# A change to a kernel

A Trainium2 kernel in raw Bass. Each change is traced through the code before it is run; then its result is given, and at the end why.

## The inputs

From the reference program:

~~~python
D_MODEL = 1024
BATCH = 1
SEQ = 256
DEPTH = 1
DEC_BATCH = 8
DEC_SEQ = 1
PAST_LEN = 256
PAGE_SIZE = 128
HEAD_DIM = 64
N_HEADS = D_MODEL // HEAD_DIM
ATTN_WIDTH = N_HEADS * HEAD_DIM
ROT_DIM = HEAD_DIM // 4
ROPE_THETA = 500000.0
MOBA_BLOCK = 256
MOBA_TOPK = 3
Q_CHUNK = 64
SSM_HEAD_DIM = 64
SSM_WIDTH = D_MODEL
SSM_HEADS = SSM_WIDTH // SSM_HEAD_DIM
SSM_GROUPS = 2
D_STATE = 128
CONV_W = 4
SSD_CHUNK = 128
CONV_DIM = SSM_WIDTH + 2 * SSM_GROUPS * D_STATE
MIX_WIDTH = ATTN_WIDTH + SSM_WIDTH
IN_COLS = 3 * ATTN_WIDTH + SSM_WIDTH + CONV_DIM + SSM_HEADS
PEER_HEADS = 8
PEER_NKEYS = 128
PEER_EXPERTS = PEER_NKEYS * PEER_NKEYS
PEER_QDIM = 256
PEER_TOPK = 16
PEER_CHUNK = 256
EPS = 1e-6
NEG_INF = -1e30
kernel_name = 'hybrid_moba_ssd_peer_step'
~~~

The reference program's inputs, by name, type and shape:

~~~text
x_prompt: float32 [1, 256, 1024]
x_sample: float32 [8, 1, 1024]
cache_k: float32 [1, 20, 128, 16, 64]
cache_v: float32 [1, 20, 128, 16, 64]
page_table: int32 [8, 2]
state_conv: float32 [1, 8, 3, 1536]
state_ssm: float32 [1, 8, 16, 64, 128]
g_mix: float32 [1, 1024]
w_in: float32 [1, 1024, 5648]
conv_w: float32 [1, 4, 1536]
conv_b: float32 [1, 1536]
dt_bias: float32 [1, 16]
a_log: float32 [1, 16]
d_skip: float32 [1, 16]
g_attn: float32 [1, 1024]
g_ssd: float32 [1, 1024]
w_out: float32 [1, 2048, 1024]
g_ffn: float32 [1, 1024]
peer_wq: float32 [1, 1024, 2048]
peer_keys: float32 [1, 8, 2, 128, 128]
peer_u: float32 [1, 16384, 1024]
peer_v: float32 [1, 16384, 1024]
g_final: float32 [1024]
~~~

## The kernel

This version passes the check below. Parts that the changes do not touch are left out, as marked.

~~~python
import math
from contextlib import ExitStack
import numpy as np
import concourse.bass as bass
from concourse import mybir
ALU = mybir.AluOpType
ACT = mybir.ActivationFunctionType
F32 = mybir.dt.float32
F32R = mybir.dt.float32r
BF16 = mybir.dt.bfloat16
U32 = mybir.dt.uint32
I32 = mybir.dt.int32
AX_X = mybir.AxisListType.X
P = 128
D = 1024
KD = D // P
TP = 256
NB = 8
NT = TP + NB
TT = TP // P
TILES = TT + 1
HD = 64
NH = 16
# ... lines 24 to 29 left out
CONV_CH = 12
# ... lines 31 to 33 left out
PROJ = 4 * KD + CONV_CH
MIXC = 2 * KD
PH = 8
NKEY = 128
TOPK = 16
RING = 4
HS, NS = 4, 6
SIDE, SPAN = 4, 32
# ... lines 42 to 44 left out
N_IN, N_OUT, N_Q = PROJ, KD * MIXC // KD, 2 * PH
# ... lines 46 to 50 left out
PIECE = 4 * P
RAW = 8
HL = 4
# ... lines 54 to 63 left out
C_ID, C_ONE, C_IOTA, C_LAST, C_ROPS, C_AM, C_CM = np.cumsum([0, P, P, P, NT, NT, 3 * P]).tolist()
# ... lines 65 to 69 left out
(P_GMIX, P_CW, P_CB, P_DSK, P_GAT, P_GSSD, P_GFFN, P_GFIN, P_DTB, P_ALOG) = np.cumsum(
    [0, KD, CONV_CH * CONV_W, CONV_CH, KD, KD, KD, KD, KD, 1]).tolist()
P_ALL = P_ALOG + 1
def constants():
# ... lines 74 to 94 left out
    sel = np.zeros((NH, KD, P), np.float32)
# ... lines 96 to 99 left out
def build(nc, t):
    ctx = ExitStack()
    with ctx:
        def sb(name, shape, dt=F32, where=ctx):
            return where.enter_context(nc.sbuf_tensor(name, shape, dt))
        def ps(name, where, shape=(P, 512)):
            return where.enter_context(nc.psum_tensor(name, list(shape), F32))
# ... lines 107 to 121 left out
        cst = sb("cst", [P, C_LAST])
        par = sb("par", [P, P_ALL])
# ... lines 124 to 134 left out
            def link(*ins):
                for x in ins:
                    x.then_inc(s, 1)
                n[0] += len(ins)
                eng.wait_ge(s, n[0])
# ... lines 140 to 142 left out
            def link(*ins):
                for x in ins:
                    x.then_inc(s, 1)
                n[0] += len(ins)
                eng.wait_ge(s, base + n[0])
# ... lines 148 to 168 left out
        wdt = sb("wdt", [P, KD, NH], where=st)
# ... lines 170 to 179 left out
        with ExitStack() as early:
# ... lines 181 to 183 left out
            rstd = sb("rstd", [P, 2, NT], where=early)
        wo = sb("wo", [P, HL, 2, PIECE], F32R, where=st)
# ... lines 186 to 195 left out
        def part(flat, at, *shape):
            n = math.prod(shape)
            names = "abcde"[:len(shape)]
            flat = flat[:, at:at + n]
            if len(shape) == 1:
                return flat
            return flat.rearrange(f"p ({' '.join(names)}) -> p {' '.join(names)}", **dict(zip(names[1:], shape[1:])))
        wide = bcb[:].rearrange("p a g b n -> p (a g b n)")
        sq, sel = part(wide, 0, KD, NT), part(wide[0:NH], KD * NT, KD, P)
# ... lines 205 to 216 left out
        dtw = part(att[0:NH], 0, 6, NT)
# ... lines 218 to 226 left out
        sel6 = part(wide, KD * NT, KD, P)
# ... lines 228 to 235 left out
        tmp6, fe6 = part(flath, 3 * NB * P, KD, NB), part(flath, 3 * NB * P + KD * NB, KD, 2, NB)
        def mix_half(x, k):
            if x == 0:
                return mixr[:, k]
            return mixs[:, k - KD // 2] if KD // 2 <= k < KD else mixr[:, MIXC + k if k < KD else MIXC + k - KD // 2]
        pj = [ps(f"pj{i}", st) for i in range(2)]
        hd = [ps(f"hd{i}", st) for i in range(2)]
        swb, bcp, xbp, yb = ps("swb", st), ps("bcp", st), ps("xbp", st), ps("yb", st)
        o6_bank = [(bcp, xbp), (swb, yb)]
        out_bank = [pj[0], pj[1], bcp, xbp, swb, yb, hd[1], hd[0]]
# ... lines 246 to 254 left out
        (cst_in, par_in, wdt_in, cmx_in, sel_in, old_in, ptab_in) = map(sem, (
            "cst_in", "par_in", "wdt_in", "cmx_in", "sel_in", "old_in", "ptab_in"))
        squared, summed, var1, root1, normed, pj_copied = map(sem, ("squared", "summed", "var1", "root1", "normed", "pj_copied"))
        dt_ready, dt_a, dt_b, dt_c, dt_d, dec_in, dd_exp, te_in, te_out, acs_ready, tok_ready, tok_copied = map(sem, (
# ... lines 259 to 265 left out
        decayed, fed, st_done, ys_done = map(sem, ("decayed", "fed", "st_done", "ys_done"))
# ... lines 267 to 278 left out
        sq_c, pre_p, pre_l, pre1, xg_done, early_out = map(sem, ("sq_c", "pre_p", "pre_l", "pre1", "xg_done", "early_out"))
        sums_read, o_hi, o_lo, o_used, mix_hi, mix_lo = map(sem, (
# ... lines 281 to 286 left out
        c_own = sem("c_own")
        HALF = NB // 4
        CT = [CONV_CH - 4 + n for n in range(4)] + list(range(KD))
        def mixer_sync(sp):
            for n in range(4):
                sp.dma_start(res[:, 2 * n:2 * n + 2], t["x"][:, 2 * n:2 * n + 2]).then_inc(x_in[n], 16)
            def tile(i):
                s = i % RING
                sp.wait_ge(ring_used[s], i // RING + 1)
                sp.dma_start(ring[:, s], t["w_ring"][i].rearrange("p (a b) -> p a b", a=KD)).then_inc(ring_full[s], 16)
            def out_tile(i):
                sp.wait_ge(o_lo, 2 * (i - N_IN - RING) + 2)
                sp.dma_start(ring[:, i % RING], t["w_ring"][i].rearrange("p (a b) -> p a b", a=KD)).then_inc(ring_full[i % RING], 16)
            def state(c):
                s = c % HS
                if c >= HS:
                    sp.wait_ge(hs_out[s], 16 * (c // HS))
                    sp.wait_ge(ys_done, c - HS + 1)
# ... lines 305 to 310 left out
            def keys(u, samples=range(SIDE)):
# ... lines 312 to 314 left out
                for j in samples:
                    for g in range(NPG):
                        at = page_of(q * SIDE + j, g)
# ... lines 318 to 320 left out
            def values(n):
                q, m, g = n // (2 * NPG), n // NPG % 2, n % NPG
                if n == 1:
                    sp.wait_ge(ys_done, KD - 1)
                    for s in (1, 2):
                        sp.wait_ge(hs_out[s], 16 * (KD // HS))
                elif n == 2:
                    sp.wait_ge(pj_copied, N_IN)
                else:
                    sp.wait_ge(unit_used, {4: KU, 5: KU + 1, 6: KU + 3, 7: KU + 4}[n])
                for j in range(SIDE):
                    at = page_of(q * SIDE + j, g)
# ... lines 333 to 335 left out
            for i in range(CONV_CH):
                tile(i)
                if i == 3:
                    sp.dma_start(ptab[:], t["page_table"]).then_inc(ptab_in, 16)
                    sp.dma_start(sel, t["sel"]).then_inc(sel_in, 16)
# ... lines 341 to 350 left out
            for c in range(KD):
                for n in range(4):
                    tile(CONV_CH + 4 * c + n)
# ... lines 354 to 359 left out
                    if c == 1:
                        if n == 0:
                            sp.wait_ge(ptab_in, 16)
                            sp.wait_ge(bc_kept, 16)
                            sp.wait_ge(silu_done, CONV_CH)
# ... lines 365 to 378 left out
            tile(N_IN)
            values(2)
            tile(N_IN + 1)
            values(4)
# ... lines 383 to 392 stand in the diff
            store(sp, t["v_out"], proj[:, V0:V0 + KD])
            sp.wait_ge(h1_done, KD)
            store(sp, t["ssm_p"], h1[:])
            sp.sem_inc(early_over, 1)
            for i in range(N_IN + RING + 2, N_IN + N_OUT + RING):
                out_tile(i)
            for s in range(HS):
                sp.wait_ge(hs_out[s], 16 * (KD // HS))
            sp.wait_ge(out_done, 16 * outs[0])
            mixer_outs.append(outs[0])
# ... lines 403 to 409 stand in the diff
            pool.wait_ge(xdt_done, 1)
            for c in range(KD):
                s, g = c % HS, c * GROUPS // KD
                pool.wait_ge(bc_in, 16)
                pool.wait_ge(st_done, c)
                for h in range(HALF, NB + HALF, HALF):
                    b = slice(h - HALF, h)
# ... lines 417 to 421 left out
                for h in range(HALF, NB + HALF, HALF):
                    b = slice(h - HALF, h)
                    sums = nc.gpsimd.tensor_tensor(hs[:, s, b], hs[:, s, b], up[:, b], ALU.add)
                sums.then_inc(st_done, 1)
            def values(n):
                q, m, g = n // (2 * NPG), n // NPG % 2, n % NPG
                pool.wait_ge(unit_used, {0: KU - 2, 3: KU - 1}[n])
                for j in range(SIDE):
                    b = q * SIDE + j
# ... lines 431 to 436 left out
            for c in range(KD - 1):
# ... lines 438 to 441 left out
                nc.gpsimd.tensor_tensor(to, mix[:, c, 0:TP], mix[:, c, 0:TP], ALU.mult).then_inc(sq_c, 1)
                if c:
                    pool.wait_ge(sq_c, c + 1)
                    if c >= 2:
# ... lines 446 to 459 stand in the diff
        def mixer_tensor(pe):
            opened(pe, *ring_used)
            def tile(i):
                s = i % RING
                pe.wait_ge(ring_full[s], 16 * (i // RING) + 16)
                if i >= 2:
                    pe.wait_ge(pj_copied, i - 1)
                for k in range(KD):
                    if i == 0:
                        pe.wait_ge(xg_done, k + 1)
                    if i == 2 and k % 4 == 0:
                        pe.wait_ge(normed, k // 4 + 1)
                    mm = nc.tensor.matmul(pj[i % 2][:, 0:NT], ring[:, s, k], (xg if i < 2 else xn)[:, k], start=(k == 0), stop=(k == KD - 1))
                mm.then_inc(ring_used[s], 1)
            pe.wait_ge(picked, 2)
            flat = pick[:].rearrange("p c h -> p (c h)")
            for n in range(18):
                nc.tensor.matmul(yb[:, 0:P], flat, flat, start=True, stop=True)
            tile(0)
# ... lines 479 to 484 stand in the diff
            mm.then_inc(dt_ready, 1)
            def scores(c):
                if c == 0:
# ... lines 488 to 490 left out
                pe.wait_ge(pj_copied, CONV_CH + 4 * c + 3)
                pe.wait_ge(qk_ready, 2 * c + 2)
                for j in range(2):
                    nc.tensor.transpose(hd[j][:, 3 * P:4 * P], proj[:, V0 + c, j * P:(j + 1) * P], ident)
                for q0, q1, k1, at in ((0, P, P, 0), (P, TP, TP, P)):
                    for j in range(2):
                        r = slice(j * HD, (j + 1) * HD)
                        mm = nc.tensor.matmul(hd[j][:, at:at + k1], proj[r, Q0 + c, q0:q1], proj[r, K0 + c, 0:k1], start=True, stop=True)
                        if q0:
                            mm.then_inc(s_ready, 1)
            def turn_probs(c):
                for j in range(2):
                    pe.wait_ge(p_ready, 2 * c + j + 1)
                    for n in range(3):
                        mm = nc.tensor.transpose(hd[j][:, n * P:(n + 1) * P], sc[:, j, n * P:(n + 1) * P], ident)
                    mm.then_inc(p_turned, 1)
            def attend(c):
                for n, (k, at) in enumerate(((0, 0), (0, P), (1, P))):
                    for j in range(2):
                        r = slice(j * HD, (j + 1) * HD)
                        if n == 0:
                            pe.wait_ge(pt_copied, 2 * c + j + 1)
                        mm = nc.tensor.matmul(hd[j][r, at:at + P], vtok[:, k, r], pt[:, j, n * P:(n + 1) * P],
# ... lines 514 to 531 left out
            def mixed(c):
# ... lines 533 to 537 left out
                pe.wait_ge(h0_copied, c + 1)
                for n, k in enumerate((0, 1, 1)):
                    for j in range(2):
                        r, at = slice(j * HD, (j + 1) * HD), j * TP + k * P
# ... lines 542 to 548 stand in the diff
                    for k in range(TT):
                        for j, src in enumerate((acs, dth, dtw[:, 4])):
                            at = (k * 3 + j) * NH
                            mm = nc.tensor.transpose(yb[:, at:at + NH], src[:, k * P:(k + 1) * P], cst[0:NH, C_ID:C_ID + NH])
# ... lines 553 to 555 left out
                    for c in range(KD):
                        mm = nc.tensor.matmul(swb[:, c * 2 * NB:(c + 1) * 2 * NB], sel[:, c], dd[:].rearrange("h a b -> h (a b)"),
                                              start=True, stop=True)
                    mm.then_inc(dd_done, 1)
                if i == 7:
                    pe.wait_ge(silu_done, 4)
                    for k in range(TT):
                        for g in range(GROUPS):
                            tk = slice(k * P, (k + 1) * P)
# ... lines 565 to 569 left out
                    pe.wait_ge(dt_a, 1)
                    for n, at in enumerate((B0, B0 + 1, C0, C0 + 1)):
                        mm = nc.tensor.transpose(hd[0][0:NB, n * P:(n + 1) * P], proj[:, at, TP:NT], ident)
                    mm.then_inc(bc_ready, 1)
            def key_unit(u):
# ... lines 575 to 578 left out
                pe.wait_ge(key_full[s], 16 * SIDE * NPG * (u // SLOTS + 1))
                for x in range(2):
                    c = 2 * cc + x
                    for j in range(SIDE):
                        mm = nc.tensor.matmul(part((swb, bcp)[q][j * SPAN:j * SPAN + NH], 0, NPG, P),
                                              q6w[:, x, q * SIDE + j, NH - 2 - 2 * c:2 * NH - 2 - 2 * c],
                                              key_slots[:, s, j, :, x], start=(c == 0), stop=(c == KD - 1))
                mm.then_inc(unit_used, 1)
            for c in range(KD):
                tile(CONV_CH + 4 * c)
                expand(c)
                tile(CONV_CH + 4 * c + 1)
                if c:
                    turn_probs(c - 1)
                tile(CONV_CH + 4 * c + 2)
# ... lines 594 to 599 left out
                tile(CONV_CH + 4 * c + 3)
# ... lines 601 to 605 left out
            def turn_sample_probs():
                pe.wait_ge(exp6, NQ)
                pe.wait_ge(pj_copied, N_IN - 1)
# ... lines 609 to 612 left out
            def value_unit(n):
                q, m, g = n // (2 * NPG), n // NPG % 2, n % NPG
                if n == 0:
                    pe.wait_ge(pts_ready, 1)
                pe.wait_ge(val_full[n], 16 * SIDE)
                for j in range(SIDE):
                    mm = nc.tensor.matmul(o6_bank[q][m][j * SPAN:j * SPAN + NH], pt6[:, q, g, j * SPAN:j * SPAN + NH],
                                          val_homes[V_HOME[n]][:, j], start=(g == 0), stop=(g == NPG - 1))
                mm.then_inc(unit_used, 1)
            pe.wait_ge(qk6_ready, 1)
            pe.wait_ge(picked, 2)
            pe.wait_ge(pj_copied, N_IN)
            for c in range(KD):
                for j in range(SIDE):
                    mm = nc.tensor.matmul(pj[1][j * SPAN:j * SPAN + NH, OWN:OWN + NQ], pick[:, c], qk6[:, c, j::SIDE],
# ... lines 628 to 637 left out
            turn_sample_probs()
            pe.wait_ge(own_copied, 1)
            group_sums(1)
            pe.wait_ge(h1_done, KD)
# ... lines 642 to 648 stand in the diff
                for m in range(2):
                    if m == 1:
                        pe.wait_ge(o_lo, a + 1)
                    for k in range(4):
                        nc.tensor.matmul(out_bank[d][:, 0:NT], wo[:, a, m, k * P:(k + 1) * P], mix_half(0, KD + 4 * a + k),
                                         start=(a + m + k == 0), stop=False)
            def out_first_low(d, a):
                pe.wait_ge(mix_lo, a + 1)
                for k in range(4):
                    mm = nc.tensor.matmul(out_bank[d][:, 0:NT], wo[:, a, 0, k * P:(k + 1) * P], mix_half(1, KD + 4 * a + k),
                                          start=False, stop=False)
                mm.then_inc(o_used, 1)
            def out_half(i, d, half, start, stop, rows=(0, 1)):
                for a in rows:
                    n = 2 * (i - N_IN) + a
                    if half:
                        pe.wait_ge(mix_lo, a + 1)
                    pe.wait_ge(o_hi, n + 1)
                    for kind, (m, x) in enumerate(((0, 0), (0, 1), (1, 0))):
                        if m == 1:
                            pe.wait_ge(o_lo, n + 1)
                        for k in range(4):
                            mm = nc.tensor.matmul(out_bank[d][:, 0:NT], wo[:, n % HL, m, k * P:(k + 1) * P],
# ... lines 672 to 677 stand in the diff
                    at = c * NB + q * SIDE
                    mm = nc.tensor.matmul(hd[1][:, at:at + SIDE], v6[:, q, c * P:(c + 1) * P], row_of, start=True, stop=True)
                mm.then_inc(v6_ready, 1)
            def spread_rates():
                pe.wait_ge(fe_ready, 2 * NQ)
                pe.wait_ge(sel6_in, 16 * SIDE)
                for c in range(KD):
                    at = KD * NB + c * 2 * NB
                    mm = nc.tensor.matmul(hd[1][:, at:at + 2 * NB], sel6[:, c], fe[:].rearrange("p a b -> p (a b)"), start=True, stop=True)
                mm.then_inc(spread6, 1)
            def late_sums():
                pe.wait_ge(var_p, 1)
                pe.wait_ge(pre_l, 1)
                nc.tensor.matmul(hd[0][:, 0:NB], ones, rr[:, 3, 0:NB], start=True, stop=True).then_inc(sum_l, 1)
            pe.sem_inc(early_over, 1)
# ... lines 693 to 698 stand in the diff
                out_first_low(0, a)
            out_half(N_IN + 1, 1, 1, True, False)
            turn_probs(KD - 1)
            value_unit(5)
            attend(KD - 1)
            pe.wait_ge(v6_masked, 2)
            out_half(N_IN + 2, 2, 1, True, False)
            pe.wait_ge(o_copied, 2 * KD)
            pe.wait_ge(pre_p, KD - 2)
# ... lines 708 to 714 stand in the diff
            values(0)
# ... lines 716 to 727 stand in the diff
            out_half(N_IN + 14, 7, 1, True, False)
# ... lines 729 to 738 stand in the diff
            act.wait_ge(var1, 1)
            nc.scalar.activation(rstd[:, 0], rstd[:, 0], ACT.Sqrt).then_inc(root1, 1)
            def copy(i):
                at = CT[i] if i < CONV_CH else (Q0, K0, V0, Z0)[(i - CONV_CH) % 4] + (i - CONV_CH) // 4
                act.wait_ge(ring_used[i % RING], i // RING + 2)
                nc.scalar.copy(proj[:, at, :], pj[i % 2][:, 0:NT]).then_inc(pj_copied, 1)
            def silu(i):
                act.wait_ge(conv_done, i + 1)
                nc.scalar.activation(proj[:, CT[i], 0:TP], cv[:, i % 2], ACT.Silu, bias=par[:, P_CB + CT[i]:P_CB + CT[i] + 1]
                                     ).then_inc(silu_done, 1)
            def silu_samples(n):
                act.wait_ge(convs_done, n + 1)
                a, b = ((KD, CONV_CH), (0, KD))[n]
# ... lines 752 to 767 left out
            def probs_out(c):
                for j in range(2):
                    act.wait_ge(p_turned, 2 * c + j + 1)
                    nc.scalar.copy(pt[:, j], hd[j][:, 0:3 * P]).then_inc(pt_copied, 1)
            def attended(c):
                for j in range(2):
                    r = slice(j * HD, (j + 1) * HD)
                    act.wait_ge(o_ready, 2 * c + j + 1)
                    nc.scalar.copy(mix[r, c, 0:TP], hd[j][r, 0:TP]).then_inc(o_copied, 1)
            def copied_early(i):
# ... lines 778 to 787 stand in the diff
            act.wait_ge(dec_in, 2)
            nc.scalar.activation(dd[:, 0], dd[:, 0], ACT.Exp).then_inc(dd_exp, 1)
            act.wait_ge(te_in, TT)
            nc.scalar.activation(dtw[:, 1, 0:TP], dtw[:, 0, 0:TP], ACT.Exp).then_inc(te_out, 1)
# ... lines 792 to 800 left out
            for i in range(6, CONV_CH):
                if i == 8:
# ... lines 803 to 805 left out
                    nc.scalar.copy(brow.rearrange("b a n -> b (a n)"), hd[0][0:NB]).then_inc(bc_copied, 1)
# ... lines 807 to 815 left out
            silu(CONV_CH - 1)
# ... lines 817 to 830 left out
            def spread(c):
# ... lines 832 to 836 left out
                for j in range(2):
                    r = slice(j * HD, (j + 1) * HD)
                    nc.scalar.copy(q6w[r, c % 2, :, NH - 2 + j], proj[r, Q0 + c, TP:NT]).then_inc(q_spread, 1)
            def gates(n):
                act.wait_ge(pj_copied, CONV_CH + 16 * n + 16)
                k = slice(Z0 + 4 * n, Z0 + 4 * n + 4)
# ... lines 843 to 851 left out
            for c in range(KD):
                if c:
                    exps(c - 1)
                copy(CONV_CH + 4 * c)
# ... lines 856 to 858 left out
                copy(CONV_CH + 4 * c + 1)
# ... lines 860 to 862 left out
                copy(CONV_CH + 4 * c + 2)
# ... lines 864 to 870 left out
                copy(CONV_CH + 4 * c + 3)
# ... lines 872 to 878 left out
            def out_high(first, end):
                for n in range(first, end):
                    s = n // 2 % RING
                    act.wait_ge(ring_full[s], 16 * ((N_IN + n // 2) // RING) + 16)
                    if n >= HL:
                        act.wait_ge(o_used, n - HL + 1)
                    nc.scalar.copy(wo[:, n % HL, 0], raw_o[:, n % RAW]).then_inc(o_hi, 1)
# ... lines 886 to 895 left out
            for n in range(GROUPS):
                act.wait_ge(var_s, n + 1)
                nc.scalar.activation(tmp[:, n], tmp[:, n], ACT.Sqrt).then_inc(root_s, 1)
                if n == 0:
                    act.wait_ge(sum_s, 2)
                    out_high(0, 2)
            for n in range(2):
                act.wait_ge(mixed_s, 4 * n + 4)
                nc.scalar.copy(mixr[:, KD + 4 * n:KD + 4 * n + 4], mix[:, KD + 4 * n:KD + 4 * n + 4]).then_inc(mix_hi, 1)
            out_high(2, 4)
            act.sem_inc(early_over, 1)
            exps(KD - 1)
            out_high(4, 6)
# ... lines 909 to 912 left out
            act.wait_ge(ys_done, KD)
            nc.scalar.activation(sq_att[:, KD - 1, 0:TP], mix[:, KD - 1, 0:TP], ACT.Square).then_inc(sq_p, 1)
            out_high(6, 8)
            act.wait_ge(var_p, 1)
            nc.scalar.activation(rr[:, 0, 0:TP], rr[:, 0, 0:TP], ACT.Sqrt).then_inc(root_p, 1)
            out_high(8, 10)
            for n in range(2):
                act.wait_ge(mixed_p, 4 * n + 4)
                nc.scalar.copy(mixr[:, 4 * n:4 * n + 4, 0:TP], mix[:, 4 * n:4 * n + 4, 0:TP]).then_inc(mix_hi, 1)
# ... lines 922 to 933 stand in the diff
            def mark(ins):
                ins.then_inc(own, 1)
                count[0] += 1
                return count[0]
            def link(*ins):
                for x in ins:
                    n = mark(x)
                dve.wait_ge(own, n)
            link(nc.vector.memset(pick[:], 0.0))
            for j in range(2):
                nc.vector.memset(pick[j * HD:(j + 1) * HD].rearrange("p c h -> p (c h)")[:, j::NH + 2], 1.0).then_inc(picked, 1)
            dve.wait_ge(par_in, 16)
            for n in range(4):
                dve.wait_ge(x_in[n], 16)
                for k in (2 * n, 2 * n + 1):
                    nc.vector.tensor_scalar(xg[:, k], res[:, k], par[:, P_GMIX + k:P_GMIX + k + 1], None, ALU.mult).then_inc(xg_done, 1)
                if n:
                    dve.wait_ge(squared, n + 1)
                    link(nc.vector.tensor_tensor(sq[:, 0:2], sq[:, 0:2], sq[:, 2 * n:2 * n + 2], ALU.add))
            nc.vector.tensor_tensor(sq[:, 0], sq[:, 0], sq[:, 1], ALU.add).then_inc(pre1, 1)
            dve.wait_ge(summed, 1)
            link(nc.vector.tensor_scalar(rstd[:, 1], hd[0][:, 0:NT], 1.0 / D, EPS, ALU.mult, ALU.add))
            nc.vector.reciprocal(rstd[:, 0], rstd[:, 1]).then_inc(var1, 1)
            dve.wait_ge(root1, 1)
            def evict_early(i):
                dve.wait_ge(ring_used[i], 2)
                nc.vector.tensor_tensor(proj[:, CT[i]], pj[i][:, 0:NT], rstd[:, 0], ALU.mult).then_inc(early_out, 1)
            evict_early(0)
            def conv(i):
                c = CT[i]
                to = cv[:, i % 2]
                cw = [par[:, P_CW + c * CONV_W + j:P_CW + c * CONV_W + j + 1] for j in range(CONV_W)]
# ... lines 966 to 969 left out
                for j in (1, 2):
                    link(nc.vector.scalar_tensor_tensor(out=to[:, j:TP], in0=proj[:, c, 0:TP - j], scalar=cw[3 - j],
                                                        in1=to[:, j:TP], op0=ALU.mult, op1=ALU.add))
                nc.vector.tensor_copy(tail_p[:, c], proj[:, c, TP - 3:TP])
                nc.vector.scalar_tensor_tensor(out=to[:, 3:TP], in0=proj[:, c, 0:TP - 3], scalar=cw[0],
                                               in1=to[:, 3:TP], op0=ALU.mult, op1=ALU.add).then_inc(conv_done, 1)
            def conv_samples(n):
                a, b = ((KD, CONV_CH), (0, KD))[n]
# ... lines 978 to 980 left out
                nc.vector.tensor_copy(tail_s[:, a:b], conv_s[:, a:b, :, 1:CONV_W])
                cwb = par[:, P_CW + a * CONV_W:P_CW + b * CONV_W].rearrange("p (c w) -> p c w", w=CONV_W).unsqueeze(2).broadcast_to(
                    [P, b - a, NB, CONV_W])
                link(nc.vector.tensor_tensor(cs4[:, a:b], conv_s[:, a:b], cwb, ALU.mult))
# ... lines 985 to 1001 stand in the diff
            link(nc.vector.tensor_scalar(w, u, 1.0, None, ALU.subtract))
            link(nc.vector.tensor_tensor(w, e, w, ALU.subtract), nc.vector.reciprocal(q, u))
            link(nc.vector.tensor_tensor(w, w, q, ALU.mult))
            conv(1)
            dve.wait_ge(dt_d, 1)
            link(nc.vector.tensor_tensor(w, w, ab, ALU.add))
            link(nc.vector.scalar_tensor_tensor(out=dth[:], in0=x, scalar=0.0, in1=w, op0=ALU.max, op1=ALU.add))
            link(nc.vector.tensor_scalar(u, dth[:], par[0:NH, P_ALOG:P_ALOG + 1], -1.0, ALU.mult, ALU.mult),
# ... lines 1010 to 1012 left out
            for k in range(TT):
                link(nc.vector.tensor_tensor_scan(acs[:, k * P:(k + 1) * P], u[:, k * P:(k + 1) * P],
                                                  q[:, k * P:(k + 1) * P], 0.0, ALU.add, ALU.add))
# ... lines 1016 to 1021 left out
            nc.vector.tensor_tensor(w[:, 0:TP], ab[:, 0:TP], dth[:, 0:TP], ALU.mult).then_inc(acs_ready, 1)
# ... lines 1023 to 1028 left out
            nc.vector.tensor_copy(tokh[:].rearrange("p k j h -> p (k j h)"), yb[:, 0:TT * 3 * NH]).then_inc(tok_copied, 1)
# ... lines 1030 to 1046 left out
            for i in range(8, CONV_CH):
# ... lines 1048 to 1091 left out
            def sample_out(c):
# ... lines 1093 to 1097 left out
                nc.vector.scalar_tensor_tensor(out=mix[:, c + KD, TP:NT], in0=proj[:, c + X0, TP:NT],
                                               scalar=par[:, P_DSK + c:P_DSK + c + 1], in1=mix[:, c + KD, TP:NT],
                                               op0=ALU.mult, op1=ALU.add).then_inc(ys_done, 1)
            def rope(c, n):
                at = (Q0, K0)[n] + c
                dve.wait_ge(pj_copied, CONV_CH + 4 * c + n + 1)
# ... lines 1104 to 1110 left out
                nc.vector.tensor_tensor(proj[:, at, :], tmp[:, 0], tmp[:, 1], ALU.add).then_inc(qk_ready, 1)
            def gate(n):
                dve.wait_ge(z_done, n + 1)
                dve.wait_ge(y_done, 4 * n + 4)
                dve.wait_ge(ys_done, 4 * n + 4)
# ... lines 1116 to 1168 left out
            def sample_factors():
                dve.wait_ge(rates6, 1)
                link(nc.vector.tensor_tensor(s6[:, 7], s6[:, 2], s6[:, 4], ALU.mult))
                link(nc.vector.tensor_tensor(s6[:, 7], s6[:, 7], s6[:, 5], ALU.add))
                link(nc.vector.reciprocal(s6[:, 7], s6[:, 7]))
                link(*[nc.vector.tensor_tensor(s6[:, 4 + x], s6[:, 4 + x], s6[:, 7], ALU.mult) for x in range(2)])
                for x in range(2):
                    for q in range(NQ):
                        nc.vector.tensor_scalar(fe[:, x, q * SIDE:(q + 1) * SIDE], row_of, s6[:, 4 + x, q:q + 1], None, ALU.mult
                                                ).then_inc(fe_ready, 1)
            def ssd_scaled(n):
                dve.wait_ge(root_s, n + 1)
                for k in range(4 * n, 4 * n + 4):
                    nc.vector.scalar_tensor_tensor(out=mix[:, KD + k], in0=mix[:, KD + k], scalar=par[:, P_GSSD + k:P_GSSD + k + 1],
                                                   in1=tmp[:, n], op0=ALU.mult, op1=ALU.mult).then_inc(mixed_s, 1)
            dve.wait_ge(qk_ready, 2 * KD)
            def group_var(n):
                dve.wait_ge(sum_s, n + 1)
                nc.vector.tensor_scalar(tmp[:, n], sum_bank[n][:, 0:NT], GROUPS / D, EPS, ALU.mult, ALU.add).then_inc(sums_read, 1)
# ... lines 1188 to 1194 left out
            def mix_low(at, n, to, cols):
                dve.wait_ge(mix_hi, at)
                k = slice(4 * n, 4 * n + 4)
                return nc.vector.tensor_tensor(to[:, :, cols], mix[:, k, cols], mixr[:, k, cols].bitcast(F32), ALU.subtract)
            lows = [mixr[:, MIXC:MIXC + 4], mixs, mixr[:, MIXC + 4:MIXC + 8], mixr[:, MIXC + 8:MIXC + 12]]
            for n in (2, 3):
                mix_low(n - 1, n, lows[n], slice(0, NT)).then_inc(mix_lo, 1)
            def values_kept(q):
                dve.wait_ge(unit_used, KU + 2 * NPG * (q + 1))
                dve.wait_ge(hs_out[1 + q], 16 * (KD // HS))
                for m, bank in enumerate(o6_bank[q]):
                    nc.vector.tensor_tensor(part(v6[:, q], m * 4 * P, NH // 2, HD), part(bank, 0, NH // 2, HD),
                                            head_of[:, m * NH // 2:(m + 1) * NH // 2].unsqueeze(2).broadcast_to([P, NH // 2, HD]),
# ... lines 1208 to 1215 left out
            link(nc.vector.tensor_scalar(rr[:, 0, 0:TP], hd[0][:, 0:TP], 1.0 / D, EPS, ALU.mult, ALU.add))
            nc.vector.reciprocal(rr[:, 0, 0:TP], rr[:, 0, 0:TP]).then_inc(var_p, 1)
            values_kept(1)
            dve.wait_ge(root_p, 1)
# ... lines 1220 to 1234 stand in the diff
            link(nc.vector.tensor_tensor(tmp6, mix[:, 0:KD, TP:NT], par[:, P_GAT:P_GAT + KD].unsqueeze(2).broadcast_to([P, KD, NB]),
                                         ALU.mult))
            dve.wait_ge(sum_l, 1)
            link(nc.vector.tensor_scalar(rr[:, 0, TP:NT], hd[0][:, 0:NB], 1.0 / D, EPS, ALU.mult, ALU.add))
# ... lines 1239 to 1243 left out
            for n in (0, 1):
                mix_low(5, n, lows[n], slice(TP, NT)).then_inc(mix_lo, 1)
# ... lines 1246 to 1251 left out
        with ExitStack() as s8:
            split = sb("split", [P, 2, KD, NT], F32R, where=s8)
            acts = sb("acts", [P, NKEY, TP], where=s8)
            hl = sb("hl", [P, HL, 2, PIECE], F32R, where=s8)
# ... lines 1256 to 1267 left out
            rows8 = part(head, 0, NB, D)
            xb, prod = part(head, NB * D, 2, D), part(head, (NB + 2) * D, D)
            gfin, y10 = part(head, (NB + 3) * D, D), part(head, (NB + 4) * D, TILES, D)
            sqd = part(head, (NB + 4 + TILES) * D, D)
# ... lines 1272 to 1295 left out
            ab = view(2, TT, PH + 1, TOPK).bitcast(U32)
# ... lines 1297 to 1301 left out
            sq8, xs = part(head, 0, KD, NT), part(head, KD * NT, KD, NT)
# ... lines 1303 to 1310 left out
            sib = [part(bank[6], 0, 2, PH + 1, TOPK), part(bank[7], P, 2, PH + 1, TOPK)]
# ... lines 1312 to 1334 left out
            with nc.Block() as block:
                @block.sync
                def _(sp):
                    mixer_sync(sp)
                    sp.dma_start(keyt, t["keys"]).then_inc(keys_in, 16)
                    for i in range(RING, N_Q):
# ... lines 1341 to 1345 left out
                        sp.dma_start(ring[:, s], t["w_ring"][N_IN + N_OUT + i].rearrange("p (a b) -> p a b", a=KD)).then_inc(ring_full[s], 16)
# ... lines 1347 to 1629 left out
                def _(act):
# ... lines 1631 to 1634 left out
                    def high(piece):
                        r = piece % RAW
                        act.wait_ge(raw_full[r], 16 * (piece // RAW) + 16)
                        if piece >= HL:
                            act.wait_ge(used, piece - HL + 1)
                        nc.scalar.copy(hl[:, r % HL, 0], raw[:, r]).then_inc(hi_done, 1)
                    for k in range(KD):
                        nc.scalar.activation(sq8[:, k], res[:, k], ACT.Square).then_inc(sq8_done, 1)
                    def q_high(n):
                        t = RING + n // 2
                        act.wait_ge(ring_full[t % RING], 16 * (base + t // RING) + 16)
                        if n >= HL:
                            act.wait_ge(q_used, n - HL + 1)
                        nc.scalar.copy(hl[:, n % HL, 0], raw[:, n % RAW]).then_inc(q_hi, 1)
# ... lines 1649 to 1757 left out
                def _(dve):
                    mixer_vector(dve)
                    for d in range(KD):
                        i = 7 + d if d < 7 else 2 * d + 1
                        dve.wait_ge(o_used, 2 * i + 2)
                        nc.vector.tensor_tensor(res[:, d, :], res[:, d, :], out_bank[d][:, 0:NT], ALU.add).then_inc(res_done, 1)
# ... lines 1764 to 1772 left out
                    for n in range(BR):
                        w = BW // BR
                        nc.vector.tensor_scalar(bkey[:, n, 0:w], iota[:, 0:w], float(n * w), None, ALU.add).then_inc(cleared, 1)
# ... lines 1776 to 1779 left out
                    nc.vector.tensor_tensor(sq8[:, 0], sq8[:, 0], sq8[:, 1], ALU.add).then_inc(pre8, 1)
# ... lines 1781 to 1858 left out
                    nc.vector.scalar_tensor_tensor(out=eidx[:], in0=ig[:, 0, TP:NT], scalar=float(P), in1=ig[:, 1, TP:NT],
                                                   op0=ALU.mult, op1=ALU.add).then_inc(eidx_done, 1)
# ... lines 1861 to 1898 left out
                    def low(g, n):
                        r = LO_V[n]
                        dve.wait_ge(hi_done, g * RAW + (N_U + r + 1))
                        nc.vector.tensor_tensor(hl[:, r % HL, 1], raw[:, r], hl[:, r % HL, 0].bitcast(F32), ALU.subtract).then_inc(lo_dve, 1)
                    def dot(b):
# ... lines 1904 to 1906 left out
                        nc.vector.tensor_reduce(hdot[:, 0, b:b + 1], prod, AX_X, ALU.add).then_inc(dot_done, 1)
# ... lines 1908 to 1954 left out
def kernel(**inputs):
# ... lines 1956 to 1968 left out
    cst, sel = constants()
    par = np.zeros((P, P_ALL), np.float32)
# ... lines 1971 to 2021 left out
~~~

## The check

Each version is built for the chip and then run in the instruction-level simulator with its race detector on. The run must end, and the outputs must be finite and agree with the reference within bounds. A version can fail by a data race, a semaphore race, a deadlock, NaN or inf, wrong values, a read of memory that it has not written, or a refusal by the build. The simulator fills memory that was never written with NaN and refuses most reads of bytes that still belong to an earlier tile.

## Change 1, to the kernel above

~~~diff
--- before.py
+++ after.py
@@ -383,10 +383,13 @@
             for i in range(N_IN + 2, N_IN + RING):
                 tile(i)
             state_out(KD - 1)
+            sp.wait_ge(ys_done, KD)
             for n in range(5, VU):
                 values(n)
             for i in range(N_IN + RING, N_IN + RING + 2):
                 out_tile(i)
+            for j in range(SIDE):
+                sp.dma_start(sel6[j * SPAN:j * SPAN + NH], t["sel"]).then_inc(sel6_in, 16)
             sp.wait_ge(qk_ready, 2 * KD)
             store(sp, t["k_out"], proj[:, K0:K0 + KD])
             sp.wait_ge(pj_copied, N_IN)
@@ -403,7 +406,7 @@
             sp.wait_ge(mixed_l, 1)
             sp.wait_ge(reopened, 1)
         def mixer_gpsimd(pool):
-            pool.wait_ge(normed, 2)
+            pool.wait_ge(dt_a, 1)
             pool.wait_ge(early_out, 2)
             nc.gpsimd.memset(q6w.rearrange("p a b n -> p (a b n)"), 0.0).then_inc(zeroed, 1)
             pool.wait_ge(dds_done, 1)
@@ -446,14 +449,13 @@
                         pool.wait_ge(pre_p, c - 1)
                     nc.gpsimd.tensor_tensor(sq_att[:, 0, 0:TP], sq_att[:, 0, 0:TP], to, ALU.add).then_inc(pre_p, 1)
             values(3)
-            pool.wait_ge(ys_done, KD)
-            for j in range(SIDE):
-                pool.dma_start(sel6[j * SPAN:j * SPAN + NH], t["sel"]).then_inc(sel6_in, 16)
             for n in range(2 * N_OUT):
                 if n == 8:
                     pool.wait_ge(early_over, 4)
                     pool.sem_clear(passing_nums)
                     pool.sem_inc(reopened, 1)
+                if n == 0:
+                    pool.wait_ge(mixed_s, 4)
                 pool.wait_ge(o_hi, n + 1)
                 nc.gpsimd.tensor_tensor(wo[:, n % HL, 1], raw_o[:, n % RAW], wo[:, n % HL, 0].bitcast(F32), ALU.subtract
                                         ).then_inc(o_lo, 1)
@@ -479,6 +481,7 @@
             pe.wait_ge(cst_in, 16)
             pe.wait_ge(pre1, 1)
             nc.tensor.matmul(hd[0][:, 0:NT], ones, sq[:, 0], start=True, stop=True).then_inc(summed, 1)
+            tile(1)
             pe.wait_ge(wdt_in, 16)
             for k in range(KD):
                 mm = nc.tensor.matmul(hd[1][0:NH, 0:NT], wdt[:, k], xg[:, k], start=(k == 0), stop=(k == KD - 1))
@@ -542,7 +545,7 @@
                         mm = nc.tensor.matmul(yb[r, at:at + P], h0[:, r] if n == 2 else xtok[:, k, r],
                                               cs[:, j] if n == 2 else wgt[:, j, k * P:(k + 1) * P], start=(n < 2), stop=(n != 1))
                 mm.then_inc(y_ready, 1)
-            for i in range(1, CONV_CH):
+            for i in range(2, CONV_CH):
                 tile(i)
                 if i == 6:
                     pe.wait_ge(acs_ready, 1)
@@ -642,7 +645,6 @@
             value_unit(0)
             value_unit(1)
             value_unit(2)
-            value_unit(3)
             def out_first(d, a):
                 pe.wait_ge(mix_hi, a + 1)
                 pe.wait_ge(o_hi, a + 1)
@@ -672,6 +674,22 @@
                                                   mix_half(x, half * KD + 4 * a + k),
                                                   start=(start and a + kind + k == 0), stop=(stop and a + kind + k == 6))
                     mm.then_inc(o_used, 1)
+            def out_closed(i, d):
+                first = 2 * (i - N_IN)
+                for a in range(2):
+                    pe.wait_ge(o_hi, first + a + 1)
+                    for m in range(2):
+                        if m == 1:
+                            pe.wait_ge(o_lo, first + a + 1)
+                        for k in range(4):
+                            nc.tensor.matmul(out_bank[d][:, 0:NT], wo[:, (first + a) % HL, m, k * P:(k + 1) * P], mix_half(0, 4 * a + k),
+                                             start=False, stop=False)
+                for a in range(2):
+                    pe.wait_ge(mix_lo, 5 + a)
+                    for k in range(4):
+                        mm = nc.tensor.matmul(out_bank[d][:, 0:NT], wo[:, (first + a) % HL, 0, k * P:(k + 1) * P], mix_half(1, 4 * a + k),
+                                              start=False, stop=(a + k == 4))
+                    mm.then_inc(o_used, 1)
             def values(q):
                 pe.wait_ge(v6_masked, 2 * q + 2)
                 for c in range(KD):
@@ -693,6 +711,7 @@
             pe.wait_ge(pj_copied, N_IN)
             pe.wait_ge(sums_read, 2)
             out_first(0, 0)
+            value_unit(3)
             value_unit(4)
             out_first(0, 1)
             for a in range(2):
@@ -708,7 +727,6 @@
             pe.wait_ge(sq_p, 1)
             nc.tensor.matmul(hd[0][:, 0:TP], ones, sq_att[:, 0, 0:TP], start=True, stop=False)
             nc.tensor.matmul(hd[0][:, 0:TP], ones, sq_att[:, KD - 1, 0:TP], start=False, stop=True).then_inc(sum_p, 1)
-            spread_rates()
             value_unit(6)
             out_half(N_IN + 3, 3, 1, True, False, (0,))
             value_unit(7)
@@ -716,12 +734,14 @@
             out_half(N_IN + 3, 3, 1, False, False, (1,))
             values(1)
             out_half(N_IN + 4, 4, 1, True, False)
+            spread_rates()
+            out_half(N_IN + 5, 5, 1, True, False)
             late_sums()
-            out_half(N_IN + 5, 5, 1, True, False)
             pe.wait_ge(att_s, 1)
             out_half(N_IN + 6, 6, 1, True, False)
-            pe.wait_ge(mix_lo, 6)
-            for d in range(6):
+            pe.wait_ge(mix_hi, 5)
+            out_closed(N_IN + 7, 0)
+            for d in range(1, 6):
                 out_half(N_IN + 7 + d, d, 0, False, True)
             out_half(N_IN + 13, 6, 0, False, True)
             pe.wait_ge(var_l, 1)
@@ -729,10 +749,11 @@
             out_half(N_IN + 15, 7, 0, False, True)
         def mixer_scalar(act):
             act.dma_start(par[:], t["par"]).then_inc(par_in, 16)
-            act.dma_start(cst[:], t["cst"][:, 0:C_LAST]).then_inc(cst_in, 16)
-            act.dma_start(wdt[:], t["w_dt"]).then_inc(wdt_in, 16)
             for n in range(4):
                 act.wait_ge(x_in[n], 16)
+                if n == 2:
+                    act.dma_start(cst[:], t["cst"][:, 0:C_LAST]).then_inc(cst_in, 16)
+                    act.dma_start(wdt[:], t["w_dt"]).then_inc(wdt_in, 16)
                 nc.scalar.activation(sq[:, 2 * n:2 * n + 2], res[:, 2 * n:2 * n + 2], ACT.Square).then_inc(squared, 1)
             act.dma_start(old_s, t["state_conv"]).then_inc(old_in, 16)
             act.dma_start(cmx[:], t["cst"][:, C_LAST:C_ALL]).then_inc(cmx_in, 16)
@@ -778,10 +799,10 @@
                 act.wait_ge(early_out, i + 1)
                 act.sem_inc(pj_copied, 1)
             copied_early(0)
+            copied_early(1)
             act.wait_ge(dt_a, 1)
             nc.scalar.activation(dtw[:, 2], dtw[:, 1], ACT.Exp, scale=-1.0).then_inc(dt_b, 1)
             nc.scalar.activation(par[0:NH, P_ALOG:P_ALOG + 1], par[0:NH, P_ALOG:P_ALOG + 1], ACT.Exp).then_inc(dt_b, 1)
-            copied_early(1)
             act.wait_ge(dt_c, 1)
             nc.scalar.activation(dtw[:, 1], dtw[:, 3], ACT.Ln).then_inc(dt_d, 1)
             copy(2)
@@ -922,12 +943,13 @@
             out_high(10, 12)
             act.wait_ge(att_s, 1)
             nc.scalar.activation(sq_att[:, :, TP:NT], mix[:, 0:KD, TP:NT], ACT.Square).then_inc(sq_l, 1)
-            out_high(12, 14)
+            out_high(12, 15)
             act.wait_ge(var_l, 1)
             nc.scalar.activation(rr[:, 0, TP:NT], rr[:, 0, TP:NT], ACT.Sqrt).then_inc(root_l, 1)
+            out_high(15, 16)
             act.wait_ge(mixed_l, 1)
             nc.scalar.copy(mixr[:, 0:KD, TP:NT], mix[:, 0:KD, TP:NT]).then_inc(mix_hi, 1)
-            out_high(14, 2 * N_OUT)
+            out_high(16, 2 * N_OUT)
         def mixer_vector(dve):
             own = c_own
             count = [0]
@@ -985,17 +1007,17 @@
                 link(nc.vector.tensor_reduce(cvs[:, a:b], cs4[:, a:b], AX_X, ALU.add))
                 nc.vector.tensor_tensor(cvs[:, a:b], cvs[:, a:b], par[:, P_CB + a:P_CB + b].unsqueeze(2).broadcast_to([P, b - a, NB]),
                                         ALU.add).then_inc(convs_done, 1)
-            x, ab, e, u, w, q = (dtw[:, j] for j in range(6))
-            dve.wait_ge(dt_ready, 1)
-            link(nc.vector.tensor_tensor(x, hd[1][0:NH, 0:NT], rstd[0:NH, 0], ALU.mult))
-            link(nc.vector.tensor_scalar(x, x, par[0:NH, P_DTB:P_DTB + 1], None, ALU.add))
-            nc.vector.scalar_tensor_tensor(out=ab, in0=x, scalar=-1.0, in1=x, op0=ALU.mult, op1=ALU.max).then_inc(dt_a, 1)
             for half in range(2):
                 k = slice(half * KD // 2, (half + 1) * KD // 2)
                 nc.vector.tensor_tensor(xn[:, k], xg[:, k], rstd[:, 0].unsqueeze(1).broadcast_to([P, KD // 2, NT]), ALU.mult
                                         ).then_inc(normed, 1)
             conv(0)
             evict_early(1)
+            x, ab, e, u, w, q = (dtw[:, j] for j in range(6))
+            dve.wait_ge(dt_ready, 1)
+            link(nc.vector.tensor_tensor(x, hd[1][0:NH, 0:NT], rstd[0:NH, 0], ALU.mult))
+            link(nc.vector.tensor_scalar(x, x, par[0:NH, P_DTB:P_DTB + 1], None, ALU.add))
+            nc.vector.scalar_tensor_tensor(out=ab, in0=x, scalar=-1.0, in1=x, op0=ALU.mult, op1=ALU.max).then_inc(dt_a, 1)
             dve.wait_ge(dt_b, 2)
             nc.vector.tensor_scalar(u, e, 1.0, None, ALU.add).then_inc(dt_c, 1)
             dve.wait_ge(dt_c, 1)
@@ -1220,15 +1242,15 @@
             for k in range(KD):
                 nc.vector.scalar_tensor_tensor(out=mix[:, k, 0:TP], in0=mix[:, k, 0:TP], scalar=par[:, P_GAT + k:P_GAT + k + 1],
                                                in1=rr[:, 0, 0:TP], op0=ALU.mult, op1=ALU.mult).then_inc(mixed_p, 1)
+            for n in (0, 1):
+                mix_low(n + 3, n, lows[n], slice(0, TP)).then_inc(mix_lo, 1)
             dve.wait_ge(spread6, 1)
             dve.wait_ge(hs_out[3], 16 * (KD // HS))
+            link(nc.vector.tensor_copy(fe6, part(hd[1], KD * NB, KD, 2, NB)))
             dve.wait_ge(v6_ready, NQ)
-            link(nc.vector.tensor_copy(fe6, part(hd[1], KD * NB, KD, 2, NB)))
             link(nc.vector.tensor_tensor(o6[:], proj[:, V0:V0 + KD, TP:NT], fe6[:, :, 1], ALU.mult),
                  nc.vector.tensor_tensor(tmp6, part(hd[1], 0, KD, NB), fe6[:, :, 0], ALU.mult))
             nc.vector.tensor_tensor(mix[:, 0:KD, TP:NT], tmp6, o6[:], ALU.add).then_inc(att_s, 1)
-            for n in (0, 1):
-                mix_low(n + 3, n, lows[n], slice(0, TP)).then_inc(mix_lo, 1)
             dve.wait_ge(sq_l, 1)
             nc.vector.tensor_reduce(rr[:, 3, 0:NB], sq_att[:, :, TP:NT].rearrange("p k b -> p b k"), AX_X, ALU.add).then_inc(pre_l, 1)
             dve.wait_ge(att_s, 1)
~~~

### Trace

1. Hunks in order.
   - SP: new `ys_done` wait; the four `sel6` loads move here from the Pool queue (`sel6`, `sel6_in`).
   - Pool: the `q6w` memset is gated by `dt_a` instead of `normed`.
   - Pool: the `ys_done` wait and `sel6` loads go; a `mixed_s` 4 wait is added at n = 0.
   - PE: `tile(1)` moves before the dt matmul (`pj[1]`, `hd[1]`), and the loop starts at 2.
   - PE: `value_unit(3)` moves after `out_first(0, 0)` (`xbp`, `pj[0]`).
   - PE: new `out_closed` for bank 0; `spread_rates` and `late_sums` move later (`hd[1]`, `hd[0]`).
   - ACT: `cst` and `wdt` loads are issued at n = 2; `copied_early(1)` moves earlier; `out_high` is split 12-15, 15-16, 16-end.
   - DVE: the dt block moves after `evict_early(1)`; two `mix_low` calls move before `spread6`; the `fe6` copy moves before the `v6_ready` wait.

2. Opening. Does delaying `cst` and `wdt` stall anything? ACT waits only on `x_in`, loaded by SP unconditionally, and PE waits `cst_in` and `wdt_in` before using them. `tile(1)` needs `ring_full[1]` at 16 and no `pj_copied`; its `xg` slices were all covered by `xg_done` in `tile(0)`. It raises `ring_used[1]` to 2, which `evict_early(1)` wants. Closed.

3. The DVE/ACT cycle at the start. DVE: normed, `conv(0)`, `evict_early(1)`, then `dt_ready`. ACT: `copied_early(0)` (early_out 1), `copied_early(1)` (early_out 2), then `dt_a`. PE: `tile(0)`, sum, `tile(1)`, dt matmul. DVE's `evict_early(1)` needs only `tile(1)`, so `early_out` 2 precedes `dt_a` with no return edge. `conv(0)`'s leading lines are left out; any need for `pj_copied` 1 is met by `copied_early(0)`. `conv(1)` comes after `dt_b`, by which time `pj_copied` is 2. `tile(2)` needs `pj_copied` 1 and `normed`; `tile(3)` needs 2, protecting `pj[1]`. No cycle.

4. `q6w` memset. Its placement is left out; suppose it lies over `early` bytes such as `rstd` or `xg`. Are all readers finished? The dt matmul's `xg` reads end before `dt_ready`, hence before `dt_a`. The dt read of `rstd` is linked before the `dt_a` instruction. `evict_early(1)` is covered by `early_out` 2. The normed multiplies sit earlier on the DVE queue than the `evict_early(1)` instruction; the Trainium skill calls that queue strict FIFO and says the next operation is held by the pipeline drain. It warns that the drain does not make a later same-engine read of new data safe, but here what matters is that old reads have ended, and `conv(0)` with its linked waits lies between. The old gate would have missed the relocated dt read; the new one covers it. Closed.

5. `hd[1]` holds the dt product until DVE's first dt read, now later. The next printed PE users of the hd banks come after `acs_ready` (i = 6) or the `dt_a` wait, both after that read. Closed.

6. `sel6` on SP. It lies at `KD * NT` in `wide`, i.e. floats 2112 to 3136 of `bcb`. Could the sample recurrence still be reading it? SP waits `ys_done` KD, raised by the last `sample_out`. Pool's final `st_done` follows its uses of `bcb`; the exact wait from DVE on `st_done` is left out, but the last `sample_out` needs the updated state. The loads total 64 on `sel6_in`, and PE waits `16 * SIDE` = 64, a full count. The source and shapes are unchanged. Closed.

7. SP order. `values(5)`, `(6)`, `(7)` wait unit_used KU+1, KU+3, KU+4; the last needs `value_unit(3)`. That now follows `out_first(0, 0)`, needing `mix_hi` 1, `o_hi` 1 and `o_lo` 1. `o_hi` 1 comes from `out_high(0, 2)`. `o_lo` 1 comes from Pool at n = 0, waiting `mixed_s` 4, raised by DVE's `ssd_scaled(0)`. DVE needs `root_s` 1 from ACT, which needs `var_s`; none of these printed steps needs `value_unit(3)`. `values_kept(0)`, which does, is defined after the `mix_low` calls for n = 2, 3, so it runs later. The two `out_tile` calls then want `o_lo` 2 and 4, i.e. `o_hi` 4 from `out_high(2, 4)`. Acyclic.

8. The clear. Pool at n = 8 waits `early_over` 4 and clears `passing_nums`, whose list is left out. `value_unit(3)` now waits `val_full[3]` after PE's own `early_over` increment. Is that wait unordered with the clear? SP increments `early_over` only after `values(7)` saw KU+4, which is `value_unit(3)` completed. So that wait precedes the clear whether listed or not. SP's new `ys_done` wait and Pool's `mixed_s` wait precede it too.

9. Bank `xbp`: `value_unit(2)` opens the group and unit 3 closes it. Between them `out_first(0, 0)` writes `pj[0]`, another bank, so by the Trainium skill's zero-region rule its start cannot clear the open group's bits.

10. `hd[1]` late. PE: `values(0)`, `values(1)`, out half 4, `spread_rates`, half 5, `late_sums`, `att_s` wait, half 6 into `hd[1]`. `values` writes columns 0..63, spread 64..191, each one-matmul groups. DVE now copies `hd[1]` into `fe6` after `spread6`, before the `v6_ready` wait; spread is last in PE order and matmuls complete in program order, so no PE write to `hd[1]` overlaps. Half 6 waits `att_s`, after both DVE reads. `late_sums` on `hd[0]` waits `var_p`, after DVE's read. Closed.

11. DVE's moved `mix_low` waits `mix_hi` 3 and 4. ACT raises them after `out_high(8, 10)`, needing o_used 5 and 6, from half 2, which precedes `sum_p`. Then n = 10, 11 need o_used 7, 8 (half 3). Half 4 needs o_hi 10 and o_lo 10; spread follows; DVE gives `att_s`; ACT gives `sq_l`. No cycle. The write into `mixs` now precedes `hs_out[3]` and `v6_ready`; where `mixs` lives is left out, so this is a residual risk. The target slices do not touch `tmp6` or `fe6` by name.

12. `out_high(12, 15)`: n = 12, 13, 14 need o_used 9, 10, 11, from halves 4 and 5 (units 8 to 11), before `late_sums` needs anything more. n = 15 needs 12, also half 5. `out_tile(N_IN + 7)` waits `o_lo` 8. After `var_l`, n = 15 precedes `mixed_l`. `out_closed` waits `o_hi` 15 and 16 with slots 2 and 3, and `o_lo` 15 and 16; Pool needs only `o_hi`. No wait on o_used 13 or later stands before o_hi 16.

13. `out_closed` sums: hi·hi and lo·hi for both rows, then hi·lo, the same three products as `out_half`. `mix_hi` totals 2 + 2 + 1 = 5, all seen. `mix_lo` totals 2 + 2 + 2 = 6; 5 covers `lows[0]` (k 0..3), 6 covers `mixs` (k 4..7). `stop` is true only at a = 1, k = 3. `start` stays false on the group opened by `out_first`. o_used rises twice, after each row's last read of its slot. Later halves for d ≥ 1 inherit `mix_lo` 6. Correct.

14. Weighing. No certain fault appears. The riskiest visible change is the `q6w` gate, closed by `dt_a` following `dt_ready` together with `early_out` 2; next is `sel6`, closed by `ys_done` KD. The unseen home of `mixs` is the remaining doubt, and a data race would be its form. The forecast is a pass.

Verdict before the run: it passes the check (chance of passing: 82 in 100).

### Result

The version passed the check.

## Why change 1 passed

A near version failed with a data race:

~~~text
RaceCondition: Single-core race (core 0)
WRITE(rstd) without proper synchronization with prior op READ(rstd) which is DVE instruction #27, but this WRITE is only synchronized with DVE instructions through #26.
Prior Instruction I-11456 : DVE TensorTensor wait:S[dt_ready]>=1 out=[dt.float32@att_set:[[2320, 16], [1, 264]]] in=[dt.float32@hd1_set:[[512, 16], [1, 264]], dt.float32@rstd_set:[[528, 16], [1, 264]]] op=AluOpType.mult  update:S[c_own]++1
Current Instruction I-2307 :  PL Memset wait:S[early_out]>=2 out=[dt.float32@rstd_set:[[528, 128], [1, 480]]] mode=Const constant=0  update:S[zeroed]++1
~~~

From that version to this one:

~~~diff
--- before.py
+++ after.py
@@ -407,5 +407,5 @@
             sp.wait_ge(reopened, 1)
         def mixer_gpsimd(pool):
-            pool.wait_ge(normed, 2)
+            pool.wait_ge(dt_a, 1)
             pool.wait_ge(early_out, 2)
             nc.gpsimd.memset(q6w.rearrange("p a b n -> p (a b n)"), 0.0).then_inc(zeroed, 1)
~~~

The easiest place to break was the gate on the Pool memset of `q6w`. The near message shows that it writes 480 floats per partition over `rstd_set`, on 128 partitions.

Change 1 moves the dt block behind `evict_early(1)`. Its first read, `link(nc.vector.tensor_tensor(x, hd[1][0:NH, 0:NT], rstd[0:NH, 0], ALU.mult))`, therefore comes after the increments of `normed` and of `early_out` 2. With `pool.wait_ge(normed, 2)` and `pool.wait_ge(early_out, 2)`, Pool knew DVE only through instruction #26. The dt multiply is #27 (I-11456), and the memset I-2307 could zero `rstd` beneath it.

The passing line is `pool.wait_ge(dt_a, 1)`. `dt_a` rises on the third dt instruction, and `link` makes DVE wait for the multiply's own `c_own` increment before going on, so `dt_a` proves that the read has ended. `early_out` 2 still covers `evict_early(1)`.

In the kernel before the change, the dt block stood in front of the `normed` multiplies, so `normed` 2 already covered the read. The deciding rule, from the code and the message, is that a wait covers no instruction that comes after the one that increments.

The trace in hindsight. The forecast was right. Step 4 decided it: it supposed that `q6w` lies over `rstd`, said "The old gate would have missed the relocated dt read", and closed it with `dt_a` and `early_out` 2. The near run's message confirms that overlap and the missed read, and the pass bears out that pair of waits. Steps 3 and 6 leaned on left-out lines: the start of `conv(0)` and the `st_done` wait. Step 8 closed its case without needing the left-out list `passing_nums`. Step 11 left open where `mixs` lies. The pass shows no race there in the simulator; the chip was not run.

To carry over. When a compute instruction that reads a buffer is moved later on its queue, re-check every wait that releases those bytes to another engine: the awaited increment must come from the reader itself, from a later compute instruction on its queue, or from an instruction that follows the reader's completion.
